# A change to a kernel

A Trainium2 kernel in raw Bass. Each change is traced through the code before it is run; then its result is given, and at the end why.

## The inputs

From the reference program:

~~~python
D_MODEL = 2048
BATCH = 1
SEQ = 512
DEPTH = 1
DEC_BATCH = 8
DEC_SEQ = 4
PAST_LEN = 2048
PAGE_SIZE = 128
N_HEADS = 8
HEAD_DIM = 128
ATTN_WIDTH = N_HEADS * HEAD_DIM
N_KV_HEADS = 2
GROUP = N_HEADS // N_KV_HEADS
KV_WIDTH = N_KV_HEADS * HEAD_DIM
IDX_HEADS = 16
IDX_DIM = 64
TOPK_MAX = 256
QBLOCK = 128
ROPE_THETA = 10000.0
CONV_WIDTH = D_MODEL - ATTN_WIDTH
CONV_KERNEL = 31
D_FF = -(-8 * D_MODEL // (3 * 256)) * 256
EPS = 1e-6
SPLIT_SIZES = (ATTN_WIDTH, KV_WIDTH, KV_WIDTH, IDX_HEADS * IDX_DIM, IDX_DIM, IDX_HEADS, 2 * CONV_WIDTH)
IN_WIDTH = sum(SPLIT_SIZES)
kernel_name = 'dsa_conformer_hybrid_step'
_gather_rows = jax.vmap(lambda rows, idx: rows[idx])
_drawn_inputs = setup_inputs
def setup_inputs(seed: int = 0) -> dict:
    key = jax.random.key(seed)
    ks = jax.random.split(key, 20)
    f32 = jnp.float32
    n_pages = PAST_LEN // PAGE_SIZE
    n_pool = (DEC_BATCH * n_pages * 5) // 4
    def nrm(k, shape, s):
        return jax.random.normal(k, shape, f32) * s
    page_table = jax.random.permutation(ks[6], n_pool)[:DEC_BATCH * n_pages].reshape(DEC_BATCH, n_pages).astype(jnp.int32)
    return {
        'x_prompt': nrm(ks[0], (BATCH, SEQ, D_MODEL), 1.0),
        'x_sample': nrm(ks[1], (DEC_BATCH, DEC_SEQ, D_MODEL), 1.0),
        'cache_k': nrm(ks[2], (DEPTH, n_pool, PAGE_SIZE, N_KV_HEADS, HEAD_DIM), 1.0),
        'cache_v': nrm(ks[3], (DEPTH, n_pool, PAGE_SIZE, N_KV_HEADS, HEAD_DIM), 1.0),
        'cache_idx_k': nrm(ks[4], (DEPTH, n_pool, PAGE_SIZE, IDX_DIM), 1.0),
        'state_conv': nrm(ks[5], (DEPTH, DEC_BATCH, CONV_KERNEL - 1, CONV_WIDTH), 0.5),
        'page_table': page_table,
        'norm_attn': 1.0 + nrm(ks[7], (DEPTH, D_MODEL), 0.05),
        'w_in': nrm(ks[8], (DEPTH, D_MODEL, IN_WIDTH), D_MODEL ** -0.5),
        'conv_dw': nrm(ks[9], (DEPTH, CONV_KERNEL, CONV_WIDTH), CONV_KERNEL ** -0.5),
        'conv_dw_bias': nrm(ks[10], (DEPTH, CONV_WIDTH), 0.02),
        'conv_ln_g': 1.0 + nrm(ks[11], (DEPTH, CONV_WIDTH), 0.05),
        'conv_ln_b': nrm(ks[12], (DEPTH, CONV_WIDTH), 0.02),
        'w_out': nrm(ks[13], (DEPTH, D_MODEL, D_MODEL), D_MODEL ** -0.5),
        'norm_ffn': 1.0 + nrm(ks[14], (DEPTH, D_MODEL), 0.05),
        'w_gate': nrm(ks[15], (DEPTH, D_MODEL, D_FF), D_MODEL ** -0.5),
        'w_up': nrm(ks[16], (DEPTH, D_MODEL, D_FF), D_MODEL ** -0.5),
        'w_down': nrm(ks[17], (DEPTH, D_FF, D_MODEL), D_FF ** -0.5),
        'norm_final': 1.0 + nrm(ks[18], (D_MODEL,), 0.05),
    }
def setup_inputs(seed=0):
    import zlib
    import numpy as np
    out = dict(_drawn_inputs(seed))
    spreads = {}
    factors = {'conv_dw_bias': 3.185, 'conv_ln_b': 6.484}
    for name, (base, spread) in spreads.items():
        noise = np.random.default_rng([zlib.crc32(name.encode()), seed]).standard_normal(out[name].shape)
        drawn = base * np.exp(spread * noise) if base else spread * noise
        out[name] = __import__('jax').numpy.asarray(drawn.astype(out[name].dtype))
    for name, factor in factors.items():
        out[name] = (out[name] * factor).astype(out[name].dtype)
    return out
~~~

## The kernel

This version passes the check below. Parts that the changes do not touch are left out, as marked.

~~~python
from contextlib import ExitStack, contextmanager
import numpy as np
import concourse.bass as bass
from concourse import mybir
F32 = mybir.dt.float32
F32R = mybir.dt.float32r
BF16 = mybir.dt.bfloat16
I32 = mybir.dt.int32
ALU = mybir.AluOpType
ACT = mybir.ActivationFunctionType
AX = mybir.AxisListType
P = 128
D = 2048
SEQ = 512
B, T = 8, 4
NS = B * T
# ... lines 17 to 19 left out
NH, NKV, HD = 8, 2, 128
# ... lines 21 to 24 left out
CW_, CK = 1024, 31
CT = CW_ // P
# ... lines 27 to 31 left out
ASCALE = float(HD) ** -0.5
# ... lines 33 to 37 left out
ND = CK - NA
# ... lines 39 to 69 left out
class Unit:
    def __init__(self, p, q):
        self.n = 4 * p + 2 + q
        self.slot = (2 + q) % RING
        self.fill = p + (2 + q) // RING + 1
        self.first = isinstance(p, int) and self.n < RING
class Chain:
    def __init__(self, eng, sem):
        self.eng, self.sem, self.n, self.reg = eng, sem, 0, 0
    def link(self, ins):
        ins.then_inc(self.sem, 1)
        self.n += 1
        self.eng.wait_ge(self.sem, self.n + self.reg)
# ... lines 83 to 90 left out
def build(nc, a, o):
    with ExitStack() as ctx:
        def sem(name):
            return ctx.enter_context(nc.semaphore(name))
        base = -(-nc.sbuf_base // 32) * 32
        ctx.enter_context(nc.sbuf_tensor("fence", [P, 53194], F32))
        def at(name, shape, dt, offset):
            return nc.alloc_sbuf_tensor_at(name, shape, dt, offset=base + offset)
# ... lines 99 to 104 left out
        ident = at("ident", [P, P], F32, C0)
        ones = at("ones", [P, P], F32, C0 + 512)
        identb = at("identb", [P, P], BF16, C0 + 1024)
        vec = at("vec", [P, 56], F32, C0 + 1280)
        cw = at("cw", [P, CT, CK], F32, C0 + 1504)
        stat = at("stat", [P, 64], F32, C0 + 2496)
        S0 = C0 + 2816
# ... lines 112 to 116 left out
        qpad = at("qpad", [P, B, NKV, 32], F32, S0 + 33600)
# ... lines 118 to 132 left out
        R0 = S0 + 62656
        lists = at("lists", [NS, 3, KS_], F32, R0 + 20672)
        cum = [at("cum0", [P, NB, PAD + RB], F32, R0), at("cum1", [P, NB, PAD + RB], F32, R0 + 20672)]
        xN = [at("xN0", [P, D], F32, R0), at("xN1", [P, D], F32, R0 + 8192), at("xN2", [P, D], F32, S0 + 54336),
              at("xN3", [P, D], F32, S0 + 17408), at("xN4", [P, D], F32, R0 + 16384)]
        xg = at("xg", [P, 2, 4, P], F32, S0 + 49728)
# ... lines 139 to 145 stand in the diff
        diag = at("diag", [P, 5, P], F32, S0 + 45376)
        idxN = at("idxN", [P, IB, NPG, ID], F32, R0)
        idxT = at("idxT", [P, 2, NPG // 2, P], F32, R0 + 16384)
        kiN = at("kiN", [P, 5, ID], F32, R0 + 24576)
        rel = at("rel", [P, 2, 512], F32, S0 + 17408)
        relI = [rel, at("rel1", [P, 2, 512], F32, S0 + 54336)]
# ... lines 152 to 160 left out
        gbuf = at("gbuf", [P, SEQ + CK - 1 + B * (CK - 1 + T)], F32, R0)
        y = at("y", [P, CT, NT], F32, R0 + 3264)
# ... lines 163 to 166 left out
        stT = at("stT", [P, CT, B * (CK - 1)], F32, S0 + 8192)
        cout = at("cout", [CK - 1 + NS, CW_], F32, S0 + 26880)
        tapS = at("tapS", [P, B, T, CK], F32, S0 + 17408)
# ... lines 170 to 198 left out
        yo = at("yo", [P, 5, D], F32, 49152)
        page = at("page", [P, B * NPG], I32, R0 + 27136)[64:65, :]
        m8 = at("m8", [P, 4, 8], F32, S0 + 36416)
        ps = ctx.enter_context(nc.psum_tensor("ps", [P, 8, 512], F32))
        s_raw = [sem(f"s_raw{i}") for i in range(RING)]
        s_hi, s_lo = sem("s_hi"), sem("s_lo")
        s_mm = sem("s_mm")
        s_ev = sem("s_ev")
        s_proj = sem("s_proj")
# ... lines 208 to 213 stand in the diff
        s_sqrt, s_sums, s_rd = sem("s_sqrt"), sem("s_sums"), sem("s_rd")
        s_dve, s_pool = sem("s_dve"), sem("s_pool")
        s_wt, s_wtc = sem("s_wt"), sem("s_wtc")
        s_is, s_ir, s_ia = sem("s_is"), sem("s_ir"), sem("s_ia")
        s_caus = sem("s_caus")
        s_page = sem("s_page")
# ... lines 220 to 257 left out
        x_rows = [a["x_prompt"][0][P * i:P * i + P, :] for i in range(4)] + [
            a["x_sample"].rearrange("b t d -> (b t) d")]
        tok = [P] * 4 + [NS]
# ... lines 261 to 274 left out
        gs = gbuf[:, SEQ + CK - 1:].rearrange("p (b s) -> p b s", b=B)
        def row_bank(i, kb):
            return ps[0:tok[i], 4 * ((i + 1) % 2) + kb, :]
# ... lines 278 to 318 left out
        def page_chunks(eng, k0, k1, landed):
# ... lines 320 to 322 left out
            for n in range(64):
# ... lines 324 to 326 left out
                if n == RSLOTS:
                    eng.wait_ge(s_mix, CT)
# ... lines 329 to 342 left out
        def _(sp):
            def load(u, src, k=UK, cols=P):
                if not u.first:
                    sp.wait_ge(s_lo, u.n - RING + 1)
                sp.dma_start(raw[:, u.slot, 0:k, 0:cols], src).then_inc(s_raw[u.slot], 16)
            def col(w, c, hf):
# ... lines 349 to 358 stand in the diff
                load(Unit(0, 2 + hf), col(w_in, COL_QI + P, hf))
            with sp.Fori(1, 4) as i:
                for q in range(4):
                    load(Unit(P_QI + i, q), col(w_in, COL_QI + 256 * i + P * (q // 2), q % 2))
            def conv_input(i):
                for q in range(4):
                    load(Unit(P_U + i, q), col(w_in, COL_U + P * i + CW_ * (q // 2), q % 2))
            conv_input(0)
            sp.wait_ge(s_page, 16)
            numbers = index_numbers(sp, NPG // 2)
            late_index_pages(sp, numbers, NPG // 2, s_iks)
            with sp.Fori(1, 8) as i:
                conv_input(i)
            with sp.Fori(0, 4) as i:
# ... lines 373 to 376 left out
            page_chunks(sp, 0, SPP, s_pg)
            def residual(i, s):
                sp.dma_start(xTr[:, s, :], xT_dram[:, bass.ds(2 * i + s, 1), :].rearrange("p a n -> p (a n)")
                             ).then_inc(s_xr[s], 16)
            for q in range(4):
                if q == 2:
                    sp.wait_ge(s_chunk, 128)
                load(Unit(P_OUT, q), col(w_out, P * (q // 2), (1 - q, q % 2)[q // 2]))
            sp.wait_ge(s_sp[0], 32)
            sp.wait_ge(s_sp[1], 32)
            sp.wait_ge(s_gl, 4)
            for s in range(2):
                residual(0, s)
            with sp.Fori(1, 8) as i:
                for q in range(4):
                    load(Unit(P_OUT + i, q), col(w_out, 256 * i + P * (q // 2), q % 2))
                    if q % 2:
                        sp.wait_ge(s_ev, M_OUT + 2 * i + q // 2 - 1)
                        residual(i, q // 2)
            sp.dma_start(gfN[:, :], a["norm_final"].rearrange("(k p) -> k p", p=P)).then_inc(s_gf, 16)
            with sp.Fori(0, CH) as c:
                p0 = P_FFN + P_CH * c
                with sp.Fori(0, CJ) as j:
                    for q in range(4):
                        load(Unit(p0 + j, q), col((w_gate, w_up)[q // 2], P * CJ * c + P * j, q % 2))
                for q in range(4):
                    hf = q // 2
                    load(Unit(p0 + CJ, q), w_down[:, bass.ds(CJ * c + DK[0] * hf, DK[hf]), P * (q % 2):P * (q % 2) + P],
                         k=DK[hf])
                with sp.Fori(1, 8) as i:
                    for q in range(4):
                        hf = q % 2
                        load(Unit(p0 + CJ + i, q),
                             w_down[:, bass.ds(CJ * c + DK[0] * hf, DK[hf]), bass.ds(256 * i + P * (q // 2), P)],
                             k=DK[hf])
            for i in range(5):
                dst = o["y_prompt"][0][P * i:P * i + P, :] if i < 4 else o["y_sample"].rearrange("b t d -> (b t) d")
                for half, done, n in ((0, s_ya, 2 * i + 5), (1, s_yd, 2 * i + 2)):
                    sp.wait_ge(done, n)
                    sp.dma_start(dst[:, D // 2 * half:D // 2 * half + D // 2],
                                 yo[0:tok[i], i, D // 2 * half:D // 2 * half + D // 2]).then_inc(s_yo, 16)
            sp.wait_ge(s_yo, 160)
            sp.wait_ge(s_kio, 32)
            sp.wait_ge(s_cvo, 48)
            sp.wait_ge(s_ko, 32)
            sp.wait_ge(s_vo, 32)
        @block.gpsimd
        def _(pool):
            pool.dma_start(vecN[0:16, :], a["norm_ffn"][0].rearrange("(k p) -> k p", p=P)).then_inc(s_const, 16)
            for n, name in enumerate(("conv_dw_bias", "conv_ln_g", "conv_ln_b")):
                pool.dma_start(vecN[16 + 8 * n:24 + 8 * n, :], a[name][0].rearrange("(k p) -> k p", p=P)
                               ).then_inc(s_const, 16)
# ... lines 429 to 437 stand in the diff
            pool.dma_start(causF[:, :], a["c_caus"]).then_inc(s_const, 16)
            for kb in range(4):
# ... lines 440 to 448 stand in the diff
                pool.dma_start(dst[:, :], a[name]).then_inc(s_const, 16)
            pool.wait_ge(s_page, 16)
            for b in range(IB):
                index_pages(pool, b, s_ik)
            numbers = index_numbers(pool, 0)
            pool.wait_ge(s_ia, 3 * IH)
            for i in range(1, 4):
                v = scP[:, SO[i] + SW[i] - P:SO[i] + SW[i]]
                nc.gpsimd.affine_select(out=v, in_=v, compare_op=ALU.is_ge, fill=INVALID, base=0,
                                        pattern=[[-1, P]], channel_multiplier=1).then_inc(s_pool, 1)
# ... lines 459 to 464 left out
            pool.dma_start(o["conv_sample"][0][:, 0:CK - 1 - T, :], a["state_conv"][0][:, T:CK - 1, :]
# ... lines 466 to 470 left out
            def tap_sums(c, a0, a1):
                for k in range(max(a0, 1), a1):
# ... lines 473 to 476 left out
                    nc.gpsimd.tensor_tensor(y2[:, :], y2[:, :], tap[(k - 1) % 2][:, :], ALU.add).then_inc(s_add, 1)
            def sampled_products(c):
# ... lines 479 to 481 left out
                for t in range(T):
                    nc.gpsimd.tensor_tensor(tapS[:, :, t, :], gs[:, :, t:t + CK], cw[:, bass.ds(c, 1), :].to_broadcast(
                        [P, B, CK]), ALU.mult).then_inc(s_smul, 1)
# ... lines 485 to 494 left out
            with pool.Fori(2, CT + 1) as i:
                conv_step(i)
            pool.wait_ge(s_co, CT)
            pool.dma_start(o["conv_prompt"][0, 0], cout[0:CK - 1, :]).then_inc(s_cvo, 16)
            pool.dma_start(o["conv_sample"][0][:, CK - 1 - T:CK - 1, :], cout[CK - 1:CK - 1 + NS, :]
# ... lines 500 to 505 left out
            for c in range(CT):
# ... lines 507 to 509 left out
            for c in range(CT):
                nc.gpsimd.tensor_tensor(y[:, c, :], y[:, c, :], rl[:, :], ALU.mult).then_inc(s_yn, 1)
# ... lines 512 to 515 left out
            store_rows(pool, o["v_prompt"][0, 0].rearrange("s k d -> s (k d)"),
                     o["v_sample"][0].rearrange("b t k d -> (b t) (k d)"), vN, s_vo)
            page_chunks(pool, SPP, 4, s_pgp)
        @block.scalar
        def _(act):
            def hi(u, cols=P):
                act.wait_ge(s_raw[u.slot], 16 * u.fill)
# ... lines 523 to 535 stand in the diff
                kb, i = divmod(n, 5)
                act.wait_ge(s_xg, n + 1)
                nc.scalar.copy(xhi[:, 4 * kb:4 * kb + 4, P * i:P * i + tok[i]], xg[:, n % 2, :, 0:tok[i]]
                               ).then_inc(s_xh, 1)
            for n in range(20):
                kb, i = divmod(n, 5)
                if i == 0 and kb >= 2:
                    act.wait_ge(s_sp[kb % 2], 16 * (kb // 2))
                act.wait_ge(s_xt, n + 1)
                nc.scalar.copy(xT[:, kb % 2, :, P * i:P * i + tok[i]],
# ... lines 546 to 568 stand in the diff
                for q in range(4):
                    hi(Unit(p, 4 + q))
            with act.Fori(0, 4) as i:
                hi4(P_QI + i)
            def keys_turned(b, g):
                act.wait_ge(s_it, 2 * b + g + 1)
                if b >= 2:
# ... lines 576 to 585 left out
            for n, (i, hh) in enumerate(HEADS):
# ... lines 587 to 590 left out
                if n == 30:
                    act.wait_ge(s_proj, 9)
                    act.wait_ge(s_pool, 5)
# ... lines 594 to 612 left out
            for c in range(CT):
# ... lines 614 to 618 left out
            def state_rows(c):
                act.wait_ge(s_tt, c + 1)
                nc.scalar.copy(cout[:, bass.ds(c * P, P)], ps[0:CK - 1 + NS, 6, 0:P]).then_inc(s_co, 1)
            def tap_products(c, a0, a1):
                for k in range(a0, a1):
# ... lines 624 to 629 left out
                    nc.scalar.activation(dst, gbuf[:, ND + k:ND + k + SEQ], ACT.Copy,
                                         scale=cw[:, bass.ds(c, 1), ND + k]).then_inc(s_tap, 1)
            def conv_highs(i):
# ... lines 633 to 635 left out
                for q in range(4):
                    tap_products(i - 1, NA * q // 4, NA * (q + 1) // 4)
                    hi(Unit(P_U + i, 4 + q))
# ... lines 639 to 649 left out
            act.wait_ge(s_ssum, CT)
# ... lines 651 to 655 left out
            for c in range(CT):
# ... lines 657 to 659 left out
                nc.scalar.activation(sq[:, c % 2, :], y[:, c, :], ACT.Square).then_inc(s_sqd, 1)
            act.wait_ge(s_sums, 3)
            nc.scalar.activation(halves(rl[:, :]), ps[:, 4:6, 0:HALF], ACT.Sqrt, bias=stat[:, 0:1], scale=1.0 / CW_
                                 ).then_inc(s_sqrt, 1)
            hi4(P_Q + 3)
            for c in range(CT):
                act.wait_ge(s_yn, c + 1)
                nc.scalar.activation(y[:, c, :], y[:, c, :], ACT.Silu, bias=vec[:, 48 + c:49 + c],
                                     scale=vec[:, 40 + c:41 + c]).then_inc(s_ysl, 1)
# ... lines 669 to 671 left out
            act.wait_ge(s_ysl, CT)
            nc.scalar.activation(stat[:, 62:63], stat[:, 0:1], ACT.Exp)
            act.wait_ge(s_ko, 32)
            for x in range(32 + 3):
                if x < 32:
# ... lines 677 to 680 left out
                    nc.scalar.activation(pP[:, x % 3, 0:w], ps[:, (0, 1, 4, 5)[x % 4], 0:w], ACT.Exp,
                                         bias=stat[:, 24 + x % 4:25 + x % 4], scale=ASCALE,
                                         accum_out=stat[:, 28 + x % 4:29 + x % 4]).then_inc(s_p, 1)
# ... lines 684 to 712 left out
            for g in range(2):
# ... lines 714 to 721 left out
                for c in range(5):
                    w = SEG if c < 4 else NS
                    nc.scalar.activation(pS[:, SEG * c:SEG * c + w], ps[:, c, 0:w], ACT.Exp, bias=stat[:, 32:33],
                                         scale=ASCALE, accum_out=stat[:, 40 + c:41 + c]).then_inc(s_gp, 1)
# ... lines 726 to 735 left out
                nc.scalar.activation(oS[:, :], ps[:, 7, 0:256], ACT.Copy, scale=stat[:, 33:34]).then_inc(s_os, 1)
# ... lines 737 to 741 left out
            def square(j):
                act.wait_ge(s_h, j + 1)
                act.wait_ge(s_sqs, j + 1)
                nc.scalar.activation(halves(sq2[:, :]), tile_of(h, j), ACT.Square).then_inc(s_sqh, 1)
# ... lines 746 to 768 left out
            act.wait_ge(s_sums, 4)
            nc.scalar.activation(halves(rstd2[:, :]), ps[:, 4:6, 0:HALF], ACT.Sqrt, bias=stat[:, 0:1], scale=1.0 / D
                                 ).then_inc(s_sqrt, 1)
            act.wait_ge(s_ct, 3)
            nc.scalar.copy(vec[:, 0:16], ps[:, 6, 0:16]).then_inc(s_cc, 1)
            def ffn_act(c, last):
                p0 = P_FFN + P_CH * c
                with act.Fori(0, CJ) as j:
                    hi(Unit(p0 + j, 4))
                    hi(Unit(p0 + j, 5))
                    act.wait_ge(s_ev, 2 * p0 + 2 * j + 2)
                    nc.scalar.activation(gt[:, :], gt[:, :], ACT.Silu).then_inc(s_silu, 1)
                    hi(Unit(p0 + j, 6))
                    hi(Unit(p0 + j, 7))
# ... lines 783 to 787 left out
                else:
                    with act.Fori(0, 7) as i:
                        for s in range(2):
                            hi(Unit(p0 + CJ + i, 4 + 2 * s))
                            hi(Unit(p0 + CJ + i, 5 + 2 * s))
                            final_square(2 * i + s)
                    final_square(14)
                    nc.scalar.activation(stat[:, 62:63], stat[:, 0:1], ACT.Sqrt)
            def final_square(j):
                act.wait_ge(s_ev, M_ALL - KT + j + 1)
                act.wait_ge(s_sqs, KT + 2 + j)
                nc.scalar.activation(halves(sqf[:, :]), tile_of(h, j), ACT.Square).then_inc(s_sqh, 1)
# ... lines 800 to 802 left out
            def rows_left(i, kb):
                act.wait_ge(s_yt, 4 * i + kb + 1)
                nc.scalar.activation(yo[0:tok[i], i, 512 * kb:512 * kb + 512], row_bank(i, kb), ACT.Copy,
                                     scale=stat[0:tok[i], 48 + i:49 + i]).then_inc(s_ya, 1)
            act.wait_ge(s_sums, 5)
            nc.scalar.activation(stat[:, 48:49], ps[:, 0, 400:401], ACT.Sqrt, bias=stat[:, 0:1], scale=1.0 / D
                                 ).then_inc(s_ya, 1)
            act.wait_ge(s_rd, 8)
            rows_left(0, 0)
            act.wait_ge(s_sums, 6)
            nc.scalar.activation(stat[:, 49:52], ps[:, 1, 401:404], ACT.Sqrt, bias=stat[:, 0:1], scale=1.0 / D
                                 ).then_inc(s_ya, 1)
            nc.scalar.activation(stat[0:NS, 52:53], ps[0:NS, 1, 404:405], ACT.Sqrt, bias=stat[0:NS, 0:1],
                                 scale=1.0 / D).then_inc(s_ya, 1)
            rows_left(0, 1)
            act.wait_ge(s_rd, 9)
# ... lines 819 to 822 left out
        def _(dve):
            ve = nc.vector
            ch = Chain(dve, s_dve)
            def lo(u, cols=P):
                dve.wait_ge(s_hi, u.n + 1)
                ve.tensor_tensor(wlo[:, u.slot, :, 0:cols], raw[:, u.slot, :, 0:cols],
                                 whi[:, u.slot, :, 0:cols].bitcast(F32), ALU.subtract).then_inc(s_lo, 1)
            def x_low(n):
                kb, i = divmod(n, 5)
                dve.wait_ge(s_xh, n + 1)
                dst = (slice(None), slice(4 * kb, 4 * kb + 4), slice(P * i, P * i + tok[i]))
                ve.tensor_tensor(xlo[dst], xg[:, n % 2, :, 0:tok[i]], xhi[dst].bitcast(F32), ALU.subtract
                                 ).then_inc(s_xl, 1)
            dve.wait_ge(s_cc, 1)
            for n in range(20):
                kb, i = divmod(n, 5)
                dve.wait_ge(s_xe, n + 1)
                if n >= 2:
                    dve.wait_ge(s_xl, n - 1)
                ve.tensor_tensor(xg[:, n % 2, :, 0:tok[i]],
                                 xT[:, kb % 2, :, P * i:P * i + tok[i]],
                                 vec[:, 4 * kb:4 * kb + 4].unsqueeze(2).to_broadcast([P, 4, tok[i]]), ALU.mult
                                 ).then_inc(s_xg, 1)
                if n >= 1:
                    x_low(n - 1)
# ... lines 848 to 868 stand in the diff
            lo(Unit(-1, 7))
            dve.wait_ge(s_rd, 7)
            dve.wait_ge(s_cc, 3)
            ch.link(ve.tensor_tensor(tab[:, 2:4, :], tab[:, 2:4, :], rstd1[:, :].unsqueeze(1).to_broadcast([P, 2, NT]),
                                     ALU.mult))
            rs2 = halves(rstd1[:, :])
# ... lines 875 to 877 left out
            ve.tensor_tensor(kiT[0:64, :], kiraw[0:64, :], tab[0:64, 2, :], ALU.mult)
            ve.tensor_tensor(rt[0:32, :], kiraw[32:64, :], tab[0:32, 3, :], ALU.mult)
            ve.tensor_tensor(rt[32:64, :], kiraw[0:32, :], tab[32:64, 3, :], ALU.mult)
            ch.link(ve.tensor_tensor(wT[:, :], kiraw[64:80, :], rstd1[0:16, :], ALU.mult))
            ch.link(ve.tensor_tensor(kiT[0:64, :], kiT[0:64, :], rt[0:64, :], ALU.add))
            ve.tensor_copy(kiT[64:128, :], kiT[0:64, :]).then_inc(s_proj, 1)
            ch.link(ve.tensor_tensor(tab[:, 0:2, :], tab[:, 0:2, :], rstd1[:, :].unsqueeze(1).to_broadcast([P, 2, NT]),
                                     ALU.mult))
            def rope(dst, slot, m, before, cos, sin, width):
                dve.wait_ge(s_proj, before)
                ve.tensor_tensor(dst, acc(slot), cos, ALU.mult)
                r = width // 2
                for p0 in range(0, P, r):
                    q0 = p0 + r if p0 // r % 2 == 0 else p0 - r
                    ins = ve.tensor_tensor(rt2[p0:p0 + r], acc(slot, q0, q0 + r), sin[p0:p0 + r], ALU.mult)
                ins.then_inc(s_ev, 1)
                dve.wait_ge(s_ev, m + 1)
                ve.tensor_tensor(dst, dst, rt2, ALU.add).then_inc(s_proj, 1)
            def pair(p, first, second, mid=None, lows=True, last_low=True, crossed=0):
                if lows:
                    lo(Unit(p, 4))
                    lo(Unit(p, 5))
# ... lines 900 to 903 left out
                if lows:
                    lo(Unit(p, 6))
                    if last_low:
                        lo(Unit(p, 7))
# ... lines 908 to 914 left out
            def head_weights():
                dve.wait_ge(s_wt, 1)
                ve.tensor_scalar(wiP[:, :, :], ps[:, 7, 0:64].rearrange("p (i h) -> p i h", i=4), ISCALE, None, ALU.mult
# ... lines 918 to 922 left out
            for n, (i, hh) in enumerate(HEADS):
# ... lines 924 to 926 left out
                if hh == 0:
                    ve.tensor_scalar(dst, src, wiP[:, i, 0:1], None, ALU.mult).then_inc(s_ia, 1)
                else:
                    dve.wait_ge(s_ia, HEADS.index((i, hh - 1)) + 1)
                    ve.scalar_tensor_tensor(dst, src, wiP[:, i, hh:hh + 1], dst,
                                            ALU.mult, ALU.add).then_inc(s_ia, 1)
            dve.wait_ge(s_pool, 5)
            dve.wait_ge(s_wt, 2)
            dve.wait_ge(s_const, 16 * NCONST)
            for par in range(2):
                r = slice(64 * par, 64 * par + 64)
                for b in range(B):
                    last = ve.scalar_tensor_tensor(wsel[r, b, par, T * b:T * b + T], ps[r, 7, T * b:T * b + T],
                                                   ISCALE, tsel[r, T * b:T * b + T], ALU.mult, ALU.mult)
# ... lines 941 to 958 left out
            dve.wait_ge(s_pool, 8)
# ... lines 960 to 971 left out
            ve.memset(gbuf[:, 0:CK - 1], 0.0).then_inc(s_xs, 1)
            even_taps, odd_taps = ps[:, 4, 0:SEQ], ps[:, 5, 0:SEQ]
            def taps(c, k0, k1):
                for k in range(k0, k1):
# ... lines 976 to 979 left out
                    elif k == 1:
                        ve.tensor_scalar(odd_taps, gbuf[:, 1:1 + SEQ], wk, None, ALU.mult).then_inc(s_conv, 1)
# ... lines 982 to 986 left out
            def convolved(c):
# ... lines 988 to 994 left out
                ve.tensor_tensor(yp, odd_taps, y2[:, :], ALU.add).then_inc(s_conv, 1)
                dve.wait_ge(s_conv, CN * c + ND + 1)
                ve.tensor_tensor(yp, even_taps, yp, ALU.add).then_inc(s_conv, 1)
            def gated(c):
# ... lines 999 to 1008 left out
                ve.tensor_copy(tg[:, CK - 1:CK - 1 + NS].rearrange("p (b t) -> p b t", b=B), gs[:, :, CK - 1:]).then_inc(s_tg, 1)
            def plain(dst, slot):
                ve.tensor_tensor(dst, acc(slot), rs2, ALU.mult).then_inc(s_ev, 1)
# ... lines 1012 to 1091 left out
            dve.wait_ge(s_stc, CT)
# ... lines 1093 to 1102 left out
            dve.wait_ge(s_tg, CT)
# ... lines 1104 to 1108 left out
            dve.wait_ge(s_sums, 2)
            ve.tensor_scalar(halves(mu[:, :]), ps[:, 6:8, 0:HALF], 1.0 / CW_, None, ALU.mult).then_inc(s_mu, 1)
# ... lines 1111 to 1113 left out
            dve.wait_ge(s_sqrt, 2)
            ve.reciprocal(rl[:, :], rl[:, :]).then_inc(s_rl, 1)
# ... lines 1116 to 1144 left out
            for x in range(32 + 4):
                if x < 32:
# ... lines 1147 to 1153 left out
                    ve.tensor_scalar(stat[:, 24 + x % 4:25 + x % 4], stat[:, 36 + x % 4:37 + x % 4], -ASCALE, None,
                                     ALU.mult).then_inc(s_nm, 1)
                if 0 <= x - 1 < 32:
# ... lines 1157 to 1159 left out
                    ve.tensor_scalar(pP[:, z % 3, 0:SW[block_head(z)[0]]], pP[:, z % 3, 0:SW[block_head(z)[0]]],
                                     stat[:, 28 + z % 4:29 + z % 4], None, ALU.mult).then_inc(s_pn, 1)
# ... lines 1162 to 1176 left out
            for g in range(2):
# ... lines 1178 to 1188 left out
                ve.tensor_scalar(stat[:, 32:33], stat[:, 34:35], -ASCALE, None, ALU.mult).then_inc(s_gm, 1)
                dve.wait_ge(s_gp, 5 * g + 5)
                ch.link(ve.reduce_sum(stat[:, 33:34], stat[:, 40:45], AX.X))
                ve.reciprocal(stat[:, 33:34], stat[:, 33:34]).then_inc(s_gn, 1)
# ... lines 1193 to 1205 left out
            def residual(j, s, count):
                dve.wait_ge(s_xr[s], count)
                ve.tensor_tensor(tile_of(h, j), acc(s), halves(xTr[:, s, :]), ALU.add).then_inc(s_ev, 1)
# ... lines 1209 to 1212 left out
                ve.tensor_tensor(sqa[:, :], sqa[:, :], sq2[:, :], ALU.add).then_inc(s_sqs, 1)
# ... lines 1214 to 1229 left out
            dve.wait_ge(s_sqrt, 3)
            ch.link(ve.reciprocal(rstd2[:, :], rstd2[:, :]))
            r22 = halves(rstd2[:, :])
            def ffn_dve(c, last):
                p0 = P_FFN + P_CH * c
                def up(j):
                    ve.tensor_tensor(halves(ut[:, :]), acc(1), r22, ALU.mult).then_inc(s_ev, 1)
                    dve.wait_ge(s_ev, 2 * (p0 + j) + 3)
                    dve.wait_ge(s_silu, CJ * c + j + 1)
                    ve.tensor_tensor(ut[:, :], ut[:, :], gt[:, :], ALU.mult).then_inc(s_hm, 1)
# ... lines 1240 to 1243 left out
                with dve.Fori(0, CJ) as j:
                    pair(p0 + j,
                         lambda: ve.tensor_tensor(halves(gt[:, :]), acc(0), r22, ALU.mult).then_inc(s_ev, 1),
                         lambda: up(j))
                def add(j, s):
                    ve.tensor_tensor(tile_of(h, j), acc(s), tile_of(h, j), ALU.add).then_inc(s_ev, 1)
# ... lines 1250 to 1265 left out
            def last_tile(t0, t1):
                parts = [(t0, t1, 2)] if t1 <= HALF else [(t0, HALF, 2), (HALF, t1, 3)]
                for u, v, bank in parts:
                    c = u - HALF * (bank - 2)
                    ins = ve.tensor_tensor(h[:, KT - 1, u:v], ps[:, bank, c:c + v - u], h[:, KT - 1, u:v], ALU.add)
                ins.then_inc(s_l15, 1)
                dve.wait_ge(s_l15, 1 if t0 == 0 else 2)
                ve.tensor_tensor(sqf[:, t0:t1], h[:, KT - 1, t0:t1], h[:, KT - 1, t0:t1], ALU.mult).then_inc(s_q15, 1)
                dve.wait_ge(s_q15, 1 if t0 == 0 else 2)
                ve.tensor_scalar(h[:, KT - 1, t0:t1], h[:, KT - 1, t0:t1], vec[:, KT - 1:KT], None, ALU.mult
                                 ).then_inc(s_h15, 1)
            def final(j, s):
                ve.tensor_tensor(tile_of(h, j), acc(s), tile_of(h, j), ALU.add).then_inc(s_ev, 1)
                dve.wait_ge(s_sqh, KT + j + 1)
                ve.tensor_scalar(tile_of(h, j), tile_of(h, j), vec[:, bass.ds(j, 1)], None, ALU.mult).then_inc(s_h, 1)
                ve.tensor_tensor(sumf[:, :], sumf[:, :], sqf[:, :], ALU.add).then_inc(s_sqs, 1)
# ... lines 1282 to 1285 left out
            def rows_left(i, kb):
                dve.wait_ge(s_yt, 4 * i + kb + 1)
                ve.tensor_scalar(yo[0:tok[i], i, 512 * kb:512 * kb + 512], row_bank(i, kb),
                                 stat[0:tok[i], 48 + i:49 + i], None, ALU.mult).then_inc(s_yd, 1)
            dve.wait_ge(s_ya, 1)
            ve.reciprocal(stat[:, 48:49], stat[:, 48:49]).then_inc(s_rd, 1)
            dve.wait_ge(s_rd, 8)
            rows_left(0, 2)
            dve.wait_ge(s_ya, 4)
            ve.reciprocal(stat[:, 49:53], stat[:, 49:53]).then_inc(s_rd, 1)
            rows_left(0, 3)
            dve.wait_ge(s_rd, 9)
# ... lines 1298 to 1301 left out
        def _(pe):
            te = nc.tensor
            def unit(u, slot, hf, k=UK, k0=0, cols=P, xh=xhi, xl=xlo, as_ready=None, t0=0, t1=None):
                pe.wait_ge(s_lo, u.n + 1)
                for t in range(t0, t1 or k):
                    if as_ready is not None:
                        pe.wait_ge(as_ready, k0 + t + 1)
                    for w, x in ((whi, xh), (whi, xl), (wlo, xh)):
                        for half in range(2):
                            ins = te.matmul(ps[0:cols, 2 * slot + half, 0:HALF], w[:, u.slot, t, 0:cols],
                                            x[:, k0 + t, HALF * half:HALF * half + HALF],
                                            start=(hf == 0 and t == 0 and w is whi and x is xh),
                                            stop=(hf == 1 and t == k - 1 and w is wlo))
                if t == k - 1:
                    ins.then_inc(s_mm, 1)
            def tile(p, s, as_ready=None):
                if not (isinstance(p, int) and p == 0 and s == 0):
                    pe.wait_ge(s_ev, 2 * p + s)
                for hf in range(2):
                    unit(Unit(p, 2 * s + hf), s, hf, k0=UK * hf, as_ready=as_ready)
            def pair(p):
                tile(p, 0)
                tile(p, 1)
            pe.wait_ge(s_vec, 16 * 2)
            te.transpose(ps[:, 0, 0:16], vecA[:, :], ident[0:16, 0:16]).then_inc(s_ct, 1)
            def x_rows_turned(n0, n1):
# ... lines 1328 to 1363 stand in the diff
            pe.wait_ge(s_proj, 1)
            for i in range(4):
                ins = te.transpose(ps[:, 7, IH * i:IH * i + IH], wT[:, P * i:P * i + P], ident[0:IH, 0:IH])
            ins.then_inc(s_wt, 1)
            pair(P_QI + 3)
            def turn(b, g):
# ... lines 1370 to 1375 left out
                for k in range(4):
                    q = 8 * g + 2 * k
                    ins = te.transpose(ps[:, g, P * k:P * k + P],
                                       idxN[:, b % IB, q:q + 2, :].rearrange("p a d -> p (a d)"), ident[:, :])
# ... lines 1380 to 1395 left out
            for i in range(4):
                te.transpose(ps[:, 4, ID * i:ID * i + ID], kiT[0:64, P * i:P * i + P], ident[0:64, 0:64])
            te.transpose(ps[0:NS, 5, 0:ID], kiT[0:64, SEQ:NT], ident[0:64, 0:64]).then_inc(s_nt, 1)
            pe.wait_ge(s_const, 16 * NCONST)
# ... lines 1400 to 1445 left out
            pe.wait_ge(s_stc, CT)
            def new_state(c):
# ... lines 1448 to 1450 left out
                te.transpose(ps[:, 6, 0:P], tg[:, :], ident[:, :]).then_inc(s_tt, 1)
# ... lines 1452 to 1458 left out
            pe.wait_ge(s_conv, CN * CT)
            pe.wait_ge(s_sbias, 1)
            pe.wait_ge(s_co, CT)
# ... lines 1462 to 1465 left out
            ins.then_inc(s_sums, 1)
            pair(P_Q + 2)
            for c in range(CT):
# ... lines 1469 to 1472 left out
                ins.then_inc(s_sqm, 1) if c < CT - 1 else ins.then_inc(s_sums, 1)
# ... lines 1474 to 1484 left out
            pe.wait_ge(s_sqrt, 2)
# ... lines 1486 to 1543 left out
            for g in range(2):
# ... lines 1545 to 1595 left out
                if g == 1:
                    pe.wait_ge(s_mix, CT)
# ... lines 1598 to 1608 left out
            def square_sums():
# ... lines 1610 to 1613 left out
                ins.then_inc(s_sums, 1)
                pe.wait_ge(s_gf, 16)
                te.transpose(ps[:, 6, 0:16], gfN[:, :], ident[0:16, 0:16]).then_inc(s_ct, 1)
            def ffn_pe(c, first):
# ... lines 1618 to 1626 left out
                for hf in range(2):
                    pe.wait_ge(s_hid, CJ * c + (DK[0] if hf == 0 else CJ))
# ... lines 1629 to 1632 left out
                with pe.Fori(1, 8) as i:
                    for s in range(2):
                        pe.wait_ge(s_ev, 2 * (p0 + CJ + i) + s)
                        for hf in range(2):
                            pe.wait_ge(s_hid, CJ * c + (DK[0] if hf == 0 else CJ))
# ... lines 1638 to 1654 left out
            te.matmul(ps[:, 0, 400:401], sqf[:, 0:P], ones[:, 0:1], start=False, stop=True, skip_group_check=True
                      ).then_inc(s_sums, 1)
# ... lines 1657 to 1662 left out
            ins.then_inc(s_sums, 1)
# ... lines 1664 to 1717 left out
~~~

## The check

Each version is built for the chip and then run in the instruction-level simulator with its race detector on. The run must end, and the outputs must be finite and agree with the reference within bounds. A version can fail by a data race, a semaphore race, a deadlock, NaN or inf, wrong values, a read of memory that it has not written, or a refusal by the build. The simulator fills memory that was never written with NaN and refuses most reads of bytes that still belong to an earlier tile.

## Change 1, to the kernel above

~~~diff
--- before.py
+++ after.py
@@ -139,7 +139,7 @@
         rowselF = at("rowselF", [P, 2, P], F32, R0 + 24576)
         causF = at("causF", [P, P], F32, R0 + 25600)
         xT = at("xT", [P, 2, 4, NT], F32, S0)
-        junk = at("junk", [P, D], F32, 40960)
+        junk = at("junk", [P, D // 2], F32, S0 + 30720)
         vecN = at("vecN", [40, P], F32, S0 + 25600)
         vecA = at("vecA", [16, P], F32, S0 + 30208)
         cwN = at("cwN", [CK, CW_], F32, S0 + 26112)
@@ -208,6 +208,7 @@
         s_vec, s_const = sem("s_vec"), sem("s_const")
         s_ct, s_cc = sem("s_ct"), sem("s_cc")
         s_xn = [sem(f"s_xn{i}") for i in range(5)]
+        s_xm = [sem(f"s_xm{i}") for i in range(5)]
         s_xt, s_xe, s_xg, s_xh, s_xl = sem("s_xt"), sem("s_xe"), sem("s_xg"), sem("s_xh"), sem("s_xl")
         s_ssq = sem("s_ssq")
         s_sp = [sem("s_sp0"), sem("s_sp1")]
@@ -349,10 +350,10 @@
                 return w[:, UK * hf:UK * hf + UK, bass.ds(c, P)]
             sp.dma_start(ident[:, :], a["c_ident"]).then_inc(s_vec, 16)
             sp.dma_start(vecA[:, :], a["norm_attn"][0].rearrange("(k p) -> k p", p=P)).then_inc(s_vec, 16)
-            for i in range(5):
-                sp.dma_start(xN[i][0:tok[i], :], x_rows[i]).then_inc(s_xn[i], 16)
-            sp.wait_ge(s_xn[3], 16)
             for hf in range(2):
+                for i in range(5):
+                    sp.dma_start(xN[i][0:tok[i], D // 2 * hf:D // 2 * hf + D // 2],
+                                 x_rows[i][:, D // 2 * hf:D // 2 * hf + D // 2]).then_inc((s_xn, s_xm)[hf][i], 16)
                 load(Unit(-1, 2 + 2 * hf), w_in[:, UK * hf:UK * hf + UK, COL_KI:COL_KI + KIW], cols=KIW)
                 load(Unit(-1, 3 + 2 * hf), col(w_in, COL_QI, hf))
             for hf in range(2):
@@ -429,9 +430,8 @@
             pool.dma_start(cwN[:, :], a["conv_dw"][0]).then_inc(s_const, 16)
             pool.dma_start(page, a["page_table"].rearrange("(o b) n -> o (b n)", o=1)).then_inc(s_page, 16)
             nc.gpsimd.memset(ones[:, :], 1.0).then_inc(s_pool, 1)
-            nc.gpsimd.memset(qpad[:, :, :, :], 0.0).then_inc(s_pool, 1)
             nc.gpsimd.memset(stat[:, :], EPS).then_inc(s_pool, 1)
-            pool.wait_ge(s_xn[4], 16)
+            pool.wait_ge(s_xm[4], 16)
             pool.dma_start(tab[:, :, :], a["c_rope"]).then_inc(s_const, 16)
             for s in range(4):
                 pool.dma_start(rowselF[NS * s:NS * s + NS, :, :], a["c_rowsel"]).then_inc(s_const, 16)
@@ -440,9 +440,10 @@
                 pool.wait_ge(s_xe, 5 * (kb + 1))
                 pool.dma_start(xT_dram[:, 4 * kb:4 * kb + 4, :], xT[:, kb % 2, :, :]).then_inc(s_sp[kb % 2], 16)
             pool.wait_ge(s_xl, 20)
-            pool.wait_ge(s_ssq, 5)
+            pool.wait_ge(s_ssq, 11)
             pool.wait_ge(s_caus, 1)
             pool.wait_ge(s_ct, 2)
+            nc.gpsimd.memset(qpad[:, :, :, :], 0.0).then_inc(s_pool, 1)
             nc.gpsimd.memset(wsel[:, :, :, :], 0.0).then_inc(s_pool, 1)
             nc.gpsimd.memset(qiS[:, :, :, :, :], 0.0).then_inc(s_pool, 1)
             for dst, name in ((hsel, "c_hsel"), (tsel, "c_tsel"), (tailm, "c_tail")):
@@ -523,13 +524,14 @@
                 if not u.first:
                     act.wait_ge(s_mm, u.n - RING + 1)
                 nc.scalar.copy(whi[:, u.slot, :, 0:cols], raw[:, u.slot, :, 0:cols]).then_inc(s_hi, 1)
-            def squares(i):
-                act.wait_ge(s_xn[i], 16)
-                if i >= 1:
-                    act.wait_ge(s_ssq, i)
-                nc.scalar.activation(junk[0:tok[i], :], xN[i][0:tok[i], :], ACT.Square,
-                                     accum_out=stat[0:tok[i], 8 + i:9 + i]).then_inc(s_ssq, 1)
-            act.wait_ge(s_pool, 3)
+            def squares(m):
+                hf, i = divmod(m, 5)
+                act.wait_ge((s_xn, s_xm)[hf][i], 16)
+                if m >= 1:
+                    act.wait_ge(s_ssq, m)
+                nc.scalar.activation(junk[0:tok[i], :], xN[i][0:tok[i], D // 2 * hf:D // 2 * hf + D // 2], ACT.Square,
+                                     accum_out=stat[0:tok[i], (8, 40)[hf] + i:(9, 41)[hf] + i]).then_inc(s_ssq, 1)
+            act.wait_ge(s_pool, 2)
             act.wait_ge(s_ct, 1)
             nc.scalar.copy(vec[:, 0:16], ps[:, 0, 0:16]).then_inc(s_cc, 1)
             def x_high(n):
@@ -546,23 +548,22 @@
                                ps[:, 4 + n % 4, :].rearrange("p (k n) -> p k n", k=4)[:, :, 0:tok[i]]).then_inc(s_xe, 1)
                 if n >= 1:
                     x_high(n - 1)
-                if n <= 2:
-                    squares(n)
-                if n in (6, 8):
-                    squares(n // 2)
-                if n == 9:
-                    act.wait_ge(s_ssq, 5)
-                    nc.scalar.activation(stat[:, 16:21], stat[:, 8:13], ACT.Sqrt, bias=stat[:, 0:1], scale=1.0 / D
-                                         ).then_inc(s_sqrt, 1)
+                if n in (7, 8, 12, 15, 17):
+                    squares((7, 8, 12, 15, 17).index(n))
                 if n in (5, 10):
                     hi(Unit(-1, 2 if n == 5 else 4), KIW)
                     hi(Unit(-1, 3 if n == 5 else 5))
             x_high(19)
+            for m in range(5, 10):
+                squares(m)
+            hi(Unit(-1, 6))
+            act.wait_ge(s_ssq, 11)
+            nc.scalar.activation(stat[:, 16:21], stat[:, 8:13], ACT.Sqrt, bias=stat[:, 0:1], scale=1.0 / D
+                                 ).then_inc(s_sqrt, 1)
+            hi(Unit(-1, 7))
             act.wait_ge(s_ct, 2)
             nc.scalar.copy(vec[:, 16:56], ps[:, 4, 0:40]).then_inc(s_cc, 1)
             nc.scalar.copy(cw[:, :, :], ps[:, 5, 0:CT * CK].rearrange("p (c k) -> p c k", c=CT)).then_inc(s_cc, 1)
-            for q in range(4, 6):
-                hi(Unit(-1, 2 + q))
             act.wait_ge(s_mm, 3)
             nc.scalar.copy(halves(kiraw[:, :]), acc(1, 0, 80)).then_inc(s_ev, 1)
             def hi4(p):
@@ -848,21 +849,22 @@
                 if n == 5:
                     lo(Unit(-1, 2), KIW)
                     lo(Unit(-1, 3))
-                if n == 11:
-                    dve.wait_ge(s_sqrt, 1)
-                    ch.link(ve.reciprocal(stat[:, 16:21], stat[:, 16:21]))
-                    for t in range(5):
-                        ve.tensor_scalar(diag[0:tok[t], t, 0:tok[t]], ident[0:tok[t], 0:tok[t]],
-                                         stat[0:tok[t], 16 + t:17 + t], None, ALU.mult).then_inc(s_rd, 1)
                 if n == 10:
                     lo(Unit(-1, 4), KIW)
                     lo(Unit(-1, 5))
             x_low(19)
+            lo(Unit(-1, 6))
+            dve.wait_ge(s_ssq, 10)
+            ve.tensor_tensor(stat[:, 8:13], stat[:, 8:13], stat[:, 40:45], ALU.add).then_inc(s_ssq, 1)
+            dve.wait_ge(s_sqrt, 1)
+            ch.link(ve.reciprocal(stat[:, 16:21], stat[:, 16:21]))
+            for t in range(5):
+                ve.tensor_scalar(diag[0:tok[t], t, 0:tok[t]], ident[0:tok[t], 0:tok[t]],
+                                 stat[0:tok[t], 16 + t:17 + t], None, ALU.mult).then_inc(s_rd, 1)
             dve.wait_ge(s_const, 16 * 11)
             ve.tensor_copy(identb[:, :], ident[:, :])
             ve.tensor_copy(rowsel[:, :, :], rowselF[:, :, :])
             ve.tensor_copy(biasP[:, 0:P], causF[:, :]).then_inc(s_caus, 1)
-            lo(Unit(-1, 6))
             dve.wait_ge(s_sums, 1)
             ve.tensor_copy(rstd1[:, 0:SEQ], ps[:, 6, :]).then_inc(s_rd, 1)
             ve.tensor_copy(rstd1[:, SEQ:NT], ps[:, 7, 0:NS]).then_inc(s_rd, 1)
@@ -1328,36 +1330,35 @@
                 for n in range(n0, min(n1, 20)):
                     kb, i = divmod(n, 5)
                     r = tok[i]
-                    if kb == 0:
-                        pe.wait_ge(s_xn[i], 16)
+                    if kb in (0, 2):
+                        pe.wait_ge((s_xn, s_xm)[kb // 2][i], 16)
                     if n >= 4:
                         pe.wait_ge(s_xe, n - 3)
                     for k in range(4):
                         ins = te.transpose(ps[:, 4 + n % 4, P * k:P * k + r],
                                            xN[i][0:r, P * (4 * kb + k):P * (4 * kb + k) + P], ident[0:r, 0:r])
                     ins.then_inc(s_xt, 1)
-            x_rows_turned(0, 9)
+            x_rows_turned(0, 5)
             pe.wait_ge(s_cc, 1)
             for kb in range(4):
                 hf, t0 = kb // 2, 4 * (kb % 2)
                 pe.wait_ge(s_xl, 5 * kb + 5)
                 unit(Unit(-1, 2 + 2 * hf), 1, hf, k0=UK * hf, cols=KIW, t0=t0, t1=t0 + 4)
-                x_rows_turned(9 + 5 * kb, 11 + 5 * kb)
+                x_rows_turned(5 + 5 * kb, 8 + 5 * kb)
                 unit(Unit(-1, 3 + 2 * hf), 0, hf, k0=UK * hf, t0=t0, t1=t0 + 4)
-                x_rows_turned(11 + 5 * kb, 14 + 5 * kb)
-                if kb == 2:
-                    pe.wait_ge(s_pool, 1)
-                    pe.wait_ge(s_rd, 5)
-                    pe.wait_ge(s_xe, 20)
-                    for i in range(4):
-                        te.matmul(ps[:, 6, P * i:P * i + P], ones[:, :], diag[:, i, :], start=True, stop=True)
-                    te.matmul(ps[:, 7, 0:NS], ones[0:NS, :], diag[0:NS, 4, 0:NS], start=True, stop=True
-                              ).then_inc(s_sums, 1)
-                    pe.wait_ge(s_const, 16 * 11)
-                    te.transpose(ps[:, 4, 0:40], vecN[:, :], ident[0:40, 0:40])
-                    for c in range(CT):
-                        ins = te.transpose(ps[:, 5, CK * c:CK * c + CK], cwN[:, P * c:P * c + P], ident[0:CK, 0:CK])
-                    ins.then_inc(s_ct, 1)
+                x_rows_turned(8 + 5 * kb, 10 + 5 * kb)
+            pe.wait_ge(s_pool, 1)
+            pe.wait_ge(s_rd, 5)
+            pe.wait_ge(s_xe, 20)
+            for i in range(4):
+                te.matmul(ps[:, 6, P * i:P * i + P], ones[:, :], diag[:, i, :], start=True, stop=True)
+            te.matmul(ps[:, 7, 0:NS], ones[0:NS, :], diag[0:NS, 4, 0:NS], start=True, stop=True
+                      ).then_inc(s_sums, 1)
+            pe.wait_ge(s_const, 16 * 11)
+            te.transpose(ps[:, 4, 0:40], vecN[:, :], ident[0:40, 0:40])
+            for c in range(CT):
+                ins = te.transpose(ps[:, 5, CK * c:CK * c + CK], cwN[:, P * c:P * c + P], ident[0:CK, 0:CK])
+            ins.then_inc(s_ct, 1)
             tile(P_QI, 1)
             with pe.Fori(1, 3) as i:
                 pair(P_QI + i)
~~~

### Trace

1. The hunks in order:
- `junk` goes from `[P, D]` at 40960 to `[P, D // 2]` at S0+30720.
- Five semaphores `s_xm` are added.
- SP loads each `xN` in two column halves, half 0 on `s_xn` and half 1 on `s_xm`, with unit loads between; `sp.wait_ge(s_xn[3], 16)` goes.
- Pool moves the `qpad` memset later. Its wait becomes `s_xm[4]`, and `s_ssq` 5 becomes 11.
- ACT `squares(m)` makes ten half-row sums in stat columns 8..12 and 40..44; the `s_pool` wait is 2; the square root moves after `x_high(19)`.
- ACT drops the squares at n = 0, 1, 2, 6, 8 and does m = 0..4 at n = 7, 8, 12, 15, 17.
- DVE adds the two column groups, then makes the reciprocals and `diag` after `x_low(19)`.
- PE waits on `s_xm` for kb 2, turns 5 row blocks before the first unit instead of 9, regroups the rest, and moves the sums matmuls and the `vecN`/`cwN` transposes after the kb loop.

2. `junk` in bytes: S0+30720 to S0+34816. `vecA` holds 30208 to 30720 and `cwN` 26112 to 30208, so both stop short. `qpad` is 8·2·32·4 = 2048 bytes from 33600 to 35648, an overlap. Does the `qpad` memset meet a junk write? Pool now waits `s_ssq` 11 first, which needs all ten squares, so the overlap closes. Lines 112 to 116 and 118 to 132 are left out, so other tenants of 30720 to 33600 cannot all be judged.

3. Loads. The `xN` slices cover columns 0:1024 and 1024:2048, each with a semaphore of its own. PE transposes of kb 0 and 1 read columns below 1024 behind `s_xn[i]`; kb 2 and 3 read the rest behind `s_xm[i]`, waited at kb 2 and carried to kb 3 on the same queue. The first unit loads have n = 0..3 with `first` true, so they wait on nothing. The removed `s_xn[3]` wait gave only arrival of a row block, not release of a buffer. Closed.

4. `s_pool` count: ones 1, stat 2, qpad 3, wsel 4, qiS 5. ACT's wait of 2 needs both early memsets, since the third comes only behind `pool.wait_ge(s_ssq, 11)`. PE's `s_pool` 1 and the later waits for 5 keep their totals.

5. `s_ssq` count: ten from ACT, each after the first with `act.wait_ge(s_ssq, m)` ahead of it; DVE waits 10 and adds the eleventh; ACT waits 11 before the square root. Every count has one way of being met. The `accum_out` slices for hf = 1 are 40+i:41+i, within the 64 columns. Rows 32..127 of columns 12 and 44 hold EPS from the memset, so the add reads written data. The units in that stretch: `hi(Unit(-1, 6))` has n = 4 and needs `s_mm` 1, which the kb 1 unit gives; DVE's `lo(Unit(-1, 6))` needs `s_hi` 5, issued before ACT's wait for 11. No cycle arises there.

6. PE row turning, first trips. The new code is `x_rows_turned(0, 5)`, then `pe.wait_ge(s_cc, 1)`, then for kb = 0 `pe.wait_ge(s_xl, 5 * kb + 5)`, which is `s_xl` >= 5. Its blocks are n = 0..4, so `s_xt` reaches 5. For n = 4 PE waits `s_xe` >= 1, which the first ACT copy gives. The `s_cc` wait is met by ACT's copy of `vec` before its loop.

7. Can `s_xl` reach 5 while `s_xt` stands at 5? ACT trips: trip n waits `act.wait_ge(s_xt, n + 1)`, copies with `s_xe`, then calls `x_high(n - 1)`. Trips 0..4 run: `s_xe` = 5, and `x_high(0)`..`x_high(3)` give `s_xh` = 4. Trip 5 begins with a wait for `s_xt` >= 6, before `x_high(4)`. So `s_xh` stays at 4.

8. DVE trips: trip n waits `dve.wait_ge(s_xe, n + 1)`, makes `xg`, then `x_low(n - 1)`. Trips 0..4 run, with `xg` 0..4 made and `x_low(0)`..`x_low(3)` done, so `s_xl` = 4. The reuse wait at trip 4, `s_xl` >= 3, is met. Trip 5 waits `s_xe` >= 6. `x_low(4)` stands after that wait, and also needs `s_xh` >= 5.

9. The state then is: PE waits for `s_xl` 5 and has 4; ACT waits for `s_xt` 6 and has 5; DVE waits for `s_xe` 6 and has 5. The sixth `s_xt` increment is block n = 5, in `x_rows_turned(5 + 5 * kb, 8 + 5 * kb)`, which PE issues after the unit behind the `s_xl` wait. The engine queues are strict FIFO for ACT and DVE, as the Trainium skill's PSUM page states, and a sequencer wait on PE is not overtaken by later transposes. No other printed line raises `s_xt`, `s_xe` or `s_xl`. The cycle PE → DVE → ACT → PE is closed.

10. Is that count right against the passing version? There `x_rows_turned(0, 9)` gave `s_xt` = 9 before the same `s_xl` 5 wait. ACT trip 5 needs 6, so `x_high(4)` and `x_low(4)` ran. The one-block lag of `x_high(n - 1)` and `x_low(n - 1)` needs 5·kb + 6 blocks turned ahead of each kb below 3. The new grouping supplies 5·kb + 5: at kb = 1 it would have 10 against 11, at kb = 2 15 against 16. Only kb = 3 would escape, since `x_low(19)` is outside the loop. The shortfall is one block and certain on every schedule.

11. Remaining places. The blocks 5..7, 8..9, 10..12, 13..14, 15..17, 18..19 leave no gap, and kb = 3 turns an empty range. The moved sums matmuls wait `s_rd` 5, `s_xe` 20 and `s_pool` 1, all given without them. Banks 4 and 5 take the `vecN`/`cwN` transposes after `s_xe` 20, so the row blocks have been copied out. `idxN` over `xN0` and `xN1` is loaded behind `s_xl` 20 and `s_ssq` 11, after every reader. None of these adds an earlier fault.

12. Weighing: layout, half loads and the sum of squares close by printed waits. The early stall in steps 6 to 9 comes before any square is taken, involves only printed lines and depends on no timing. The forecast is a hang of PE, ACT and DVE at the sixth row block.

Verdict before the run: it deadlocks (chance of passing: 2 in 100).

### Result

The version deadlocked.

~~~text
DeadlockException: Deadlock detected!
simulate(): machine quiescent with 17 timeline(s) still parked — deadlock:
  core 0 I-175: parked on SemWait { wait: SyncWait { sync_type: semaphore, id: 105, ant_name: Some("s_lo"), wait_mode: sem_ge_imm, wait_value: Some(1), wait_reg: None }, receive_overhead_ns: 0 }
  core 0 I-2044: parked on SemWait { wait: SyncWait { sync_type: semaphore, id: 124, ant_name: Some("s_xe"), wait_mode: sem_ge_imm, wait_value: Some(10), wait_reg: None }, receive_overhead_ns: 8 }
  core 0 I-3897: parked on SemWait { wait: SyncWait { sync_type: semaphore, id: 123, ant_name: Some("s_xt"), wait_mode: sem_ge_imm, wait_value: Some(6), wait_reg: None }, receive_overhead_ns: 8 }
  core 0 I-5416: parked on SemWait { wait: SyncWait { sync_type: semaphore, id: 124, ant_name: Some("s_xe"), wait_mode: sem_ge_imm, wait_value: Some(6), wait_reg: None }, receive_overhead_ns: 11 }
[cut]
~~~

## Trying a fix

Steps 6 to 10 found this. ACT's line is `s_xt` 6, DVE's `s_xe` 6; Pool's `s_xe` 10 and SP's `s_lo` 1 follow from them. PE's `s_xl` 5 is likely cut. Each group must end one block later: 6, 11, 16, 20.

~~~diff
--- before.py
+++ after.py
@@ -1339,5 +1339,5 @@
                                            xN[i][0:r, P * (4 * kb + k):P * (4 * kb + k) + P], ident[0:r, 0:r])
                     ins.then_inc(s_xt, 1)
-            x_rows_turned(0, 5)
+            x_rows_turned(0, 6)
             pe.wait_ge(s_cc, 1)
             for kb in range(4):
@@ -1345,7 +1345,7 @@
                 pe.wait_ge(s_xl, 5 * kb + 5)
                 unit(Unit(-1, 2 + 2 * hf), 1, hf, k0=UK * hf, cols=KIW, t0=t0, t1=t0 + 4)
-                x_rows_turned(5 + 5 * kb, 8 + 5 * kb)
+                x_rows_turned(6 + 5 * kb, 9 + 5 * kb)
                 unit(Unit(-1, 3 + 2 * hf), 0, hf, k0=UK * hf, t0=t0, t1=t0 + 4)
-                x_rows_turned(8 + 5 * kb, 10 + 5 * kb)
+                x_rows_turned(9 + 5 * kb, 11 + 5 * kb)
             pe.wait_ge(s_pool, 1)
             pe.wait_ge(s_rd, 5)
~~~

Before kb 0, 1 and 2 PE has now turned 6, 11 and 16 blocks, so the lagging `x_high` and `x_low` reach `s_xl` 5, 10 and 15; the cap at 20 covers the rest. Block 5 needs only `s_xe` 2, and block 10 takes its `s_xm` wait, whose loads wait on nothing. The ten squares and the later sums then run for the first time. The main risk is an unseen tenant of the new `junk` bytes. Chance of passing: 85 in 100.

The patched version passed the check.

The pass confirms the regrouping; the patched version was not run on a chip. It cures the hang and keeps the change, ending the first range and starting each range in the kb loop one block later. The first try's "Each group must end one block later: 6, 11, 16, 20" is false in its last number: the failing version already reached 20 after kb 2, and the cap holds it there. The pass bears out the half loads and the new `junk` place only jointly.

## Why change 1 failed

The rule comes from the code: ACT and DVE wait for block n before they finish block n - 1, so before each kb below 3, 5·kb + 6 blocks must be turned. Before the change, 9 blocks turned ahead of the first wait, and 14 and 19 ahead of the next two, protected these lines. A chip would hang too, since no printed instruction can raise any of the three semaphores (not run).

The trace in hindsight. Steps 6 to 9 decided it, and step 10 gave the exact shortfall of one block for kb 0, 1 and 2; these steps hold. Step 5's "needs `s_mm` 1" rested on a RING value that is not printed; SP's parked wait fits RING = 4, as its next load is likely n = 4. Step 2 left open other tenants of the bytes at S0+30720 to S0+33600, so step 12's "layout" among the things that "close by printed waits" claims more than step 2 showed. The patched version keeps that layout, which settles it for the checker only. The run showed no second fault.

To carry over. When a producer's blocks are regrouped around a wait on a consumer's count, and the consumers process block n - 1 only after waiting for block n, check that at least one block more than the awaited count is issued before every such wait, except the last, which a call after the loop drains.
